# A change to a kernel

A Trainium2 kernel in Tile. Each change is traced through the code before it is run; then its result is given, and at the end why.

## The inputs

From the reference program:

~~~python
D_MODEL = 1024
BATCH = 1
SEQ = 512
DEPTH = 2
N_MIXERS = 2
D_FF = 2816
CONV_WIDTH = 3
MLSTM_HEADS = 4
MLSTM_QK_DIM = D_MODEL // 2 // MLSTM_HEADS
MLSTM_V_DIM = D_MODEL // MLSTM_HEADS
MLSTM_CHUNK = 64
MLSTM_IN_DIM = 2 * MLSTM_HEADS * MLSTM_QK_DIM + 2 * MLSTM_HEADS * MLSTM_V_DIM + 2 * MLSTM_HEADS
NORM_EPS = 1e-6
kernel_name = "hybrid_shortconv_mlstm_macaron"
_drawn_inputs = setup_inputs
def setup_inputs(seed: int = 0) -> dict:
    key = jax.random.key(seed)
    ks = jax.random.split(key, 20)
    D, F = D_MODEL, D_FF
    n_conv = (DEPTH + 1) // 2
    n_ml = DEPTH // 2
    nrm = lambda k, shape, scale: jax.random.normal(k, shape, jnp.float32) * scale
    forget_bias = jnp.linspace(3.0, 6.0, MLSTM_HEADS, dtype=jnp.float32)
    b_gates = jnp.concatenate([
        nrm(ks[10], (n_ml, MLSTM_HEADS), 0.1),
        forget_bias[None, :] + nrm(ks[11], (n_ml, MLSTM_HEADS), 0.1)], axis=-1)
    return {
        "x": nrm(ks[0], (BATCH, SEQ, D), 1.0),
        "norm_g": 1.0 + nrm(ks[1], (DEPTH, 3, D), 0.02),
        "ffn_w_gate": nrm(ks[2], (DEPTH, 2, D, F), D ** -0.5),
        "ffn_w_up": nrm(ks[3], (DEPTH, 2, D, F), D ** -0.5),
        "ffn_w_down": nrm(ks[4], (DEPTH, 2, F, D), F ** -0.5),
        "conv_w_in": nrm(ks[5], (n_conv, D, 3 * D), D ** -0.5),
        "conv_w": nrm(ks[6], (n_conv, CONV_WIDTH, D), CONV_WIDTH ** -0.5),
        "conv_w_out": nrm(ks[7], (n_conv, D, D), D ** -0.5),
        "mlstm_w_in": nrm(ks[8], (n_ml, D, MLSTM_IN_DIM), D ** -0.5),
        "mlstm_b_gates": b_gates,
        "mlstm_head_norm": 1.0 + nrm(ks[12], (n_ml, MLSTM_HEADS, MLSTM_V_DIM), 0.02),
        "mlstm_w_out": nrm(ks[9], (n_ml, D, D), D ** -0.5),
        "final_norm_g": 1.0 + nrm(ks[13], (D,), 0.02),
    }
def setup_inputs(seed=0):
    import zlib
    import numpy as np
    out = dict(_drawn_inputs(seed))
    spreads = {}
    factors = {}
    for name, (base, spread) in spreads.items():
        noise = np.random.default_rng([zlib.crc32(name.encode()), seed]).standard_normal(out[name].shape)
        drawn = base * np.exp(spread * noise) if base else spread * noise
        out[name] = __import__('jax').numpy.asarray(drawn.astype(out[name].dtype))
    for name, factor in factors.items():
        out[name] = (out[name] * factor).astype(out[name].dtype)
    return out
~~~

## The kernel

This version passes the check below. Parts that the changes do not touch are left out, as marked.

~~~python
from contextlib import ExitStack
import concourse.bass as bass
import concourse.tile as tile
from concourse import mybir
from concourse._compat import with_exitstack
F32 = mybir.dt.float32
F32R = mybir.dt.float32r
I32 = mybir.dt.int32
AF = mybir.ActivationFunctionType
ALU = mybir.AluOpType
P = 128
S = 512
NT = S // P
D = 1024
KD = D // P
FF = 2816
NF = FF // P
NH = 4
DQK = 128
DV = 256
EPS = 1e-6
CB = 8
VW = DV + 2
VP = (NH * DV + 8) // 3
C_G = 0
C_CW = 48
C_HN = 72
C_BG = 80
# ... lines 29 to 37 stand in the diff
    PSUM = bass.MemoryType.PSUM
# ... lines 39 to 46 stand in the diff
    mmp = ctx.enter_context(tc.tile_pool(name="mmp", bufs=6, space=PSUM))
    smp = ctx.enter_context(tc.tile_pool(name="smp", bufs=2, space=PSUM))
    prm = const.tile([P, C_END], F32, name="prm")
    ident = const.tile([P, P], F32, name="ident")
    tri = const.tile([P, P], F32, name="tri")
    ones = const.tile([P, P], F32, name="ones")
    avg = const.tile([P, 1], F32, name="avg")
    avgr = const.tile([P, P], F32R, name="avgr")
    def gcol(idx, d):
        return prm[:, C_G + idx * KD + d : C_G + idx * KD + d + 1]
# ... lines 57 to 103 stand in the diff
            fetch()
        return loaded[pos["chunk"]]
    def next_block():
        if pos["left"] == 0:
            pos["cur"] = next_chunk()
            pos["left"] = CB
        b = CB - pos["left"]
        pos["left"] -= 1
        wh, wl = pos["cur"]
        return wh[:, b * P : (b + 1) * P], wl[:, b * P : (b + 1) * P]
    def mm3(ps, lh, ll, rh, rl, first, last):
        nc.tensor.matmul(ps, lhsT=lh, rhs=rh, start=first, stop=False)
        nc.tensor.matmul(ps, lhsT=lh, rhs=rl, start=False, stop=False)
        nc.tensor.matmul(ps, lhsT=ll, rhs=rh, start=False, stop=last)
    def group(ps, hs, ls, n):
        for k in range(n):
            wh, wl = next_block()
            mm3(ps, wh, wl, hs[k], ls[k], k == 0, k == n - 1)
    def blk(name, p=P, n=S):
        return blkp.tile([P, 516], F32, tag="blk", name=name)[:p, :n]
    def split(src, name, n=S, p=P):
        h = blkp.tile([P, 516], F32R, tag="blk", name=f"{name}h")[:p, :n]
        l = blkp.tile([P, 516], F32R, tag="blk", name=f"{name}l")[:p, :n]
        nc.scalar.copy(h, src)
        nc.vector.tensor_tensor(l, src, f32(h), op=ALU.subtract)
        return h, l
    def rsqrt(y, t, xm, x, n=None):
# ... lines 131 to 133 left out
        nc.vector.tensor_scalar(
            y.bitcast(I32), t.bitcast(I32), -1.0, float(0x5F3759DF), op0=ALU.mult, op1=ALU.add
        )
        nc.vector.tensor_scalar_mul(xm, x, -0.5)
        for _ in range(3):
            nc.vector.tensor_tensor(t, y, y, op=ALU.mult)
            nc.vector.tensor_tensor(t, t, xm, op=ALU.mult)
            nc.vector.scalar_tensor_tensor(y, t, 1.5, y, op0=ALU.add, op1=ALU.mult)
    def rsqrt_small(x, n, name):
        y, t, xm = (
            sml.tile([P, n], F32, tag=f"rs_{k}", name=f"{name}_{k}") for k in "ytm"
        )
        rsqrt(y, t, xm, x)
        return y
    class Norm:
# ... lines 149 to 168 stand in the diff
            if d == 0:
                self.ss = sml.tile([P, S], F32, tag="ss", bufs=1, name=f"ss{self.idx}")
                if self.idx == 0:
                    nc.gpsimd.tensor_tensor(self.ss, h, h, op=ALU.mult)
                else:
                    nc.scalar.activation(self.ss, h, AF.Square)
            else:
                sq = tmp.tile([P, S], F32, tag="sq", name=f"sq{self.idx}_{d}")
                nc.scalar.activation(sq, h, AF.Square)
                eng = nc.gpsimd if self.idx == 0 else nc.vector
                eng.tensor_tensor(self.ss, self.ss, sq, op=ALU.add)
        def stats(self):
            n = self.idx
            sh = tmp.tile([P, S], F32R, tag="t1", name=f"sh{n}")
            sl = tmp.tile([P, S], F32R, tag="t2", name=f"sl{n}")
            nc.scalar.copy(sh, self.ss)
            nc.vector.tensor_tensor(sl, self.ss, f32(sh), op=ALU.subtract)
            ps = smp.tile([P, 512], F32, tag="sm", name=f"st{n}")
            nc.tensor.matmul(ps, lhsT=avgr, rhs=sh, start=True, stop=False)
            nc.tensor.matmul(ps, lhsT=avgr, rhs=sl, start=False, stop=True)
            self.rb = sml.tile([P, S], F32, tag="rb", bufs=1, name=f"rb{n}")
            t = tmp.tile([P, S], F32, tag="sq", name=f"rt{n}")
            xm = tmp.tile([P, S], F32, tag="sq", name=f"rx{n}")
            nc.vector.tensor_scalar_add(self.ss, ps, EPS)
            rsqrt(self.rb, t, xm, self.ss)
        def columns(self):
            ps = smp.tile([P, 512], F32, tag="sm", name="rcp")
            for t in range(NT):
                nc.tensor.matmul(
                    ps[:, t : t + 1], lhsT=self.rb[0:1, t * P : (t + 1) * P],
                    rhs=ones[0:1, 0:1], start=True, stop=True,
                )
            self.rcol = sml.tile([P, NT], F32, tag="rcol", bufs=1, name="rcol")
# ... lines 202 to 250 stand in the diff
        nc.sync.dma_start(gb, a["g_last"].rearrange("p (h c) -> p h c", h=2))
# ... lines 252 to 257 stand in the diff
                for j in range(0, P, 32):
                    nc.vector.transpose(
                        zt[j : j + 32, :, d * P + i : d * P + i + 32], r[i : i + 32, :, j : j + 32]
                    )
        def product(y, t, k, w):
            wh, wl = w
            kk = (k % 2) * W
# ... lines 265 to 271 stand in the diff
            zo = zg[:, t, :] if hf else o
            sq = tmp.tile([P, S], F32, tag="sq", name=f"fsq{hf}_{t}")
            n = W // 2 if hf else W
# ... lines 275 to 281 stand in the diff
            nc.vector.tensor_tensor(zo, o, gb[:, hf, :], op=ALU.mult)
            z[hf][t] = zo
            if hf == 0:
                nc.vector.tensor_scalar(
                    ss[:, t, 0:1], ss[:, t, 0:1], -0.5 / D, -0.5 * EPS, op0=ALU.mult, op1=ALU.add
                )
                if t == NT - 1:
                    nc.scalar.activation(warm, ss[:, t, 0:1], AF.Sqrt, scale=-2.0)
        def store(t):
            xm, y0, t1 = (
                sml.tile([P, 1], F32, tag=f"rl_{k}", name=f"rl{k}{t}") for k in "xyt"
            )
            for c in (1, 2):
                nc.vector.scalar_tensor_tensor(
                    xm, ss[:, t, c : c + 1], -0.5 / D, ss[:, t, 0:1] if c == 1 else xm,
                    op0=ALU.mult, op1=ALU.add,
                )
            nc.scalar.activation(y0, xm, AF.Sqrt, scale=-2.0)
            nc.vector.reciprocal(y0, y0)
            nc.vector.scalar_tensor_tensor(t1, y0, xm, y0, op0=ALU.mult, op1=ALU.mult)
            nc.vector.scalar_tensor_tensor(y0, t1, 1.5, y0, op0=ALU.add, op1=ALU.mult)
            nc.scalar.activation(z[0][t], z[0][t], AF.Copy, scale=y0)
            nc.vector.tensor_scalar_mul(z[1][t], z[1][t], y0)
            for hf in (1, 0):
                (nc.scalar if hf == 0 else nc.sync).dma_start(
                    out[t * P : (t + 1) * P, hf * W : (hf + 1) * W], z[hf][t]
                )
# ... lines 309 to 321 stand in the diff
        late = [next_chunk() for _ in range(LATE)]
        for t in range(NT):
            for k in range(NF - 2 * LATE, NF):
                product(Y[t], t, k, late[k // 2 - NF // 2])
            gather(1, t, Y[t])
            store(t)
    def conv_mixer(norm, nxt):
        ph, pl = [None] * KD, [None] * KD
        def epilogue(i, C, H, B):
            w = lambda k: prm[:, C_CW + k * KD + i : C_CW + k * KD + i + 1]
            c1 = tmp.tile([P, S], F32, tag="t1", name=f"cc_{i}")
            h1 = tmp.tile([P, S], F32, tag="t2", name=f"ch_{i}")
            u = blkp.tile([P, 516], F32, tag="blk", name=f"cu_{i}")
            nc.vector.memset(u[:, 0:2], 0.0)
            nc.vector.tensor_tensor(c1, C, norm.rb, op=ALU.mult)
            nc.vector.tensor_tensor(h1, H, norm.rb, op=ALU.mult)
            nc.vector.tensor_tensor(u[:, 2 : 2 + S], c1, h1, op=ALU.mult)
            nc.vector.tensor_scalar_mul(c1, u[:, 0:S], w(0))
            for k in (1, 2):
                nc.vector.scalar_tensor_tensor(
                    c1, u[:, k : k + S], w(k), c1, op0=ALU.mult, op1=ALU.add
                )
            nc.vector.tensor_tensor(h1, B, norm.rb, op=ALU.mult)
            nc.vector.tensor_tensor(h1, h1, c1, op=ALU.mult)
            ph[i], pl[i] = split(h1, f"cp_{i}")
        for i in range(KD):
            C = psum(f"C_{i}")
            group(C, norm.xh, norm.xl, KD)
            H = psum(f"H_{i}")
            group(H, norm.xh, norm.xl, KD)
            if i == 0:
                norm.stats()
            B = psum(f"B_{i}")
            group(B, norm.xh, norm.xl, KD)
            epilogue(i, C, H, B)
        for d in range(KD):
            Y = psum(f"CY_{d}")
            group(Y, ph, pl, KD)
            nc.vector.tensor_tensor(res[d], Y, res[d], op=ALU.add)
            nxt(d)
    def mlstm_mixer(norm, nxt):
        xh, xl = norm.xh, norm.xl
        sig = [None] * 8
        ph, pl = [None] * 8, [None] * 8
        vh = [blkp.tile([P, 2, VW], F32R, tag="blk", name=f"vh{n}") for n in range(2 * NT)]
        vl = [blkp.tile([P, 2, VW], F32R, tag="blk", name=f"vl{n}") for n in range(2 * NT)]
# ... lines 368 to 371 left out
        def values(piece):
            V = [psum(f"V{piece}_{t}") for t in range(NT)]
            for c in range(4):
                wh, wl = next_chunk()
                if piece == 0 and c == 2:
                    norm.stats()
                for t in range(NT):
                    ts = slice(t * P, (t + 1) * P)
# ... lines 380 to 387 left out
        def values_out(piece, V):
            for t in range(NT):
                r = norm.rcol[:, t : t + 1]
                lo = piece * VP - 8
                for hd in range(NH):
# ... lines 393 to 396 left out
                    n, cs = (hd // 2) * NT + t, slice(b - hd * DV, e - hd * DV)
# ... lines 398 to 402 left out
        def osig(*ii):
            fins = []
            for i in ii:
                O = psum(f"O_{i}")
# ... lines 407 to 411 left out
                o1 = tmp.tile([P, S], F32, tag="t1", name=f"o1_{i}")
# ... lines 413 to 418 left out
        norm.columns()
        z = sml.tile([P, NT, 8], F32, tag="z", bufs=1, name="z")
        for t in range(NT):
            nc.vector.scalar_tensor_tensor(
                z[:, t, :], V0[t][:, 0:8], norm.rcol[:, t : t + 1], prm[:, C_BG : C_BG + 8],
                op0=ALU.mult, op1=ALU.add,
# ... lines 425 to 427 left out
        zi, zf = z[:, :, 0:NH], z[:, :, NH : 2 * NH]
        def sm16(name):
            return sml.tile([P, NT, NH], F32, tag=name, bufs=1, name=name)
        e, q, lf, s2 = sm16("lg_e"), sm16("lg_q"), sm16("lg_f"), sm16("lg_s")
        nc.vector.scalar_tensor_tensor(e, zf, -1.0, zf, op0=ALU.mult, op1=ALU.max)
        nc.scalar.activation(e, e, AF.Exp, scale=-1.0)
        nc.vector.tensor_scalar_add(q, e, 2.0)
        nc.vector.reciprocal(q, q)
        nc.vector.tensor_tensor(e, e, q, op=ALU.mult)
        nc.vector.tensor_tensor(s2, e, e, op=ALU.mult)
        nc.vector.tensor_scalar(q, s2, 2.0 / 17.0, 2.0 / 15.0, op0=ALU.mult, op1=ALU.add)
        for c in (13, 11, 9, 7, 5, 3):
            nc.vector.tensor_tensor(q, q, s2, op=ALU.mult)
            nc.vector.tensor_scalar_add(q, q, 2.0 / c)
        nc.vector.tensor_tensor(q, q, s2, op=ALU.mult)
        nc.vector.scalar_tensor_tensor(q, q, 2.0, e, op0=ALU.add, op1=ALU.mult)
        nc.vector.scalar_tensor_tensor(lf, zf, 0.0, q, op0=ALU.min, op1=ALU.subtract)
        Mx = cols = sel = ar = mr = None
        def gate_rows():
            nonlocal Mx, sel, ar, mr
            rows = {}
            for nm, src in (("ig", zi), ("lfr", lf)):
                rp = smp.tile([P, 512], F32, tag="sm", name=f"rp_{nm}")
                for t in range(NT):
                    nc.tensor.matmul(
                        rp[0:NH, t * P : (t + 1) * P], lhsT=src[:, t, :], rhs=ident,
                        start=True, stop=True,
                    )
                rows[nm] = blk(nm, NH)
                nc.scalar.copy(rows[nm], rp[0:NH, :])
            ig, lfr = rows["ig"], rows["lfr"]
            Fc, ar, Mx, mr, row1 = (blk(x, NH) for x in ("Fc", "ar", "Mx", "mr", "row1"))
            nc.gpsimd.memset(row1, 1.0)
            sel = blkp.tile([P, 516], F32R, tag="blk", name="sel")[:NH, :S]
            sel = sel.rearrange("p (h c) -> p h c", h=NH)
            for h in range(NH):
                nc.gpsimd.affine_select(
                    out=sel[:, h, :], in_=ones[0:NH, :], compare_op=ALU.is_equal, fill=0.0,
                    base=-h, pattern=[[0, P]], channel_multiplier=1,
                )
            nc.vector.tensor_tensor_scan(Fc, row1, lfr, 0.0, op0=ALU.mult, op1=ALU.add)
            nc.vector.tensor_tensor(ar, ig, Fc, op=ALU.subtract)
            nc.vector.tensor_tensor_scan(Mx, ar, ar, 0.0, op0=ALU.max, op1=ALU.max)
            nc.vector.tensor_tensor_scan(mr, lfr, ig, 0.0, op0=ALU.add, op1=ALU.max)
            nc.scalar.activation(mr, mr, AF.Exp, scale=-1.0)
            Mx = split(Mx, "Mx", p=NH)
        def gate_columns():
            nonlocal cols
            cp = smp.tile([P, 512], F32, tag="sm", name="cp")
            for n, src in enumerate((ar, mr)):
                for t in range(NT):
                    c0 = n * 16 + t * NH
                    nc.tensor.matmul(
                        cp[:, c0 : c0 + NH], lhsT=src[:, t * P : (t + 1) * P],
                        rhs=ident[0:NH, 0:NH], start=True, stop=True,
                    )
            cols = sml.tile([P, 2, NT, NH], F32, tag="cols", bufs=1, name="cols")
            nc.vector.tensor_copy(
                cols, cp[:, :32].rearrange("p (n t h) -> p n t h", n=2, h=NH)
            )
        def qk(hd, between=None):
            o = []
            for nm, sc in (("q", 1.0), ("k", DQK ** -0.5)):
                Q = psum(f"{nm}{hd}")
                group(Q, xh, xl, KD)
                if nm == "q" and between:
                    between()
                q1 = tmp.tile([P, S], F32, tag="t2", name=f"{nm}s{hd}")
                nc.vector.scalar_tensor_tensor(
                    q1, Q, sc, norm.rb, op0=ALU.mult, op1=ALU.mult
                )
                o.append(split(q1, f"{nm}{hd}"))
            return o
        def scores(hd, qs):
            (qh, ql), (kh, kl) = qs
            mb = smp.tile([P, 512], F32, tag="sm", name=f"mb{hd}")
            nc.tensor.matmul(mb, lhsT=sel[:, hd, :], rhs=Mx[0], start=True, stop=False)
            nc.tensor.matmul(mb, lhsT=sel[:, hd, :], rhs=Mx[1], start=False, stop=True)
            mbs = blk(f"mbs{hd}")
            nc.scalar.copy(mbs, mb)
            big = [
                [blkp.tile([P, 516], F32R, tag="blk", name=f"P{x}{hd}_{n}") for n in range(3)]
                for x in "hl"
            ]
            where = [(0, 0), (1, 0), (2, 0), (1, 384)]
            PT = []
            for j in range(NT):
                n = S - j * P
                js = slice(j * P, (j + 1) * P)
                ps = psum(f"S{hd}_{j}")[:, :n]
                mm3(ps, kh[:, js], kl[:, js], qh[:, j * P :], ql[:, j * P :], True, True)
                w = tmp.tile([P, S], F32, tag="t1", name=f"w{hd}_{j}")[:, :n]
                nc.vector.tensor_scalar(
                    w, mbs[:, j * P :], cols[:, 0, j, hd : hd + 1], 0.0,
                    op0=ALU.subtract, op1=ALU.max,
                )
                nc.scalar.activation(w, w, AF.Exp, scale=-1.0)
                nc.vector.tensor_tensor(w[:, :P], w[:, :P], tri, op=ALU.mult)
                nc.vector.tensor_tensor(w, ps, w, op=ALU.mult)
                b, c0 = where[j]
                h, l = big[0][b][:, c0 : c0 + n], big[1][b][:, c0 : c0 + n]
                nc.scalar.copy(h, w)
                nc.vector.tensor_tensor(l, w, f32(h), op=ALU.subtract)
                PT.append((h, l))
            return PT
        def attend(hd, PT):
            hf, hh = hd // 2, hd % 2
            ss = sml.tile([P, NT], F32, tag="hss", name=f"hss{hd}")
            hq = []
            for i in range(NT):
                ps = psum(f"N{hd}_{i}")
                for j in range(i + 1):
                    cs = slice((i - j) * P, (i - j + 1) * P)
                    mm3(
                        ps[:, :VW], PT[j][0][:, cs], PT[j][1][:, cs],
                        vh[hf * NT + j][:, hh, :], vl[hf * NT + j][:, hh, :], j == 0, j == i,
                    )
                dn = sml.tile([P, 1], F32, tag="dn", name=f"dn{hd}_{i}")
                den = ps[:, DV : DV + 1]
# ... lines 547 to 555 left out
                sq = tmp.tile([P, S], F32, tag="sq", name=f"hsq{hd}_{i}")
# ... lines 557 to 566 left out
        def turn(hd, hq):
            for c in range(2):
                vc = hd * 2 + c
                tp = smp.tile([P, 512], F32, tag="sm", name=f"T{hd}_{c}")
                for i in range(NT):
                    nc.tensor.transpose(
                        out=tp[:, i * P : (i + 1) * P],
                        in_=hq[i][:, c * P : (c + 1) * P],
                        identity=ident,
                    )
                o = tmp.tile([P, S], F32, tag="t2", name=f"ho{hd}_{c}")
                nc.vector.scalar_tensor_tensor(
                    o, tp, prm[:, C_HN + vc : C_HN + vc + 1], sig[vc],
                    op0=ALU.mult, op1=ALU.mult,
                )
                ph[vc], pl[vc] = split(o, f"mp{vc}")
# ... lines 583 to 606 left out
        def out_part(Y, blocks, ks):
            for k in ks:
                wh, wl = blocks[k]
# ... lines 610 to 617 left out
        for d in range(KD):
            if d == 0:
                Y = Y0
                out_part(Y, b0, range(6, 8))
            elif d == 1:
                Y = Y1
                out_part(Y, b1, range(6, 8))
            else:
                Y = psum(f"MY_{d}")
                group(Y, ph, pl, KD)
            nc.vector.tensor_tensor(res[d], Y, res[d], op=ALU.add)
            nxt(d)
    res = []
    for d in range(KD):
        r = resp.tile([P, S], F32, tag="res", name=f"res{d}")
        res.append(r)
    nc.vector.memset(ones, 1.0)
    nc.vector.memset(avg, 1.0 / D)
    nc.vector.memset(f32(avgr), 1.0 / D)
# ... lines 637 to 646 left out
    warm = sml.tile([P, 1], F32, tag="warm", bufs=1, name="warm")
    nc.scalar.activation(warm, ones[:, 0:1], AF.Silu)
    wps = smp.tile([P, 512], F32, tag="sm", name="wps")
    for _ in range(WARM):
        nc.tensor.matmul(wps[:, :P], lhsT=avgr, rhs=avgr, start=True, stop=True)
    for step in START:
        if isinstance(step, int):
            nc.sync.dma_start(res[step], a["xT"][step])
        else:
# ... lines 656 to 671 stand in the diff
    mlstm_w_in, mlstm_b_gates, mlstm_head_norm, mlstm_w_out, final_norm_g,
):
    import numpy as np
    import concourse.bacc as bacc
    from concourse.bass_utils import run_bass_kernel_spmd
    def c(t):
# ... lines 678 to 688 stand in the diff
    mw = np.asarray(mlstm_w_in)[0]
    mv = np.concatenate([mw[:, 3072:3080], mw[:, 1024:2048]], axis=1)
    mv = mv.reshape(4, 2, P, 3, VP).transpose(3, 0, 2, 1, 4)
    prm = np.concatenate(
        [
            np.asarray(norm_g).reshape(6 * KD, P).T,
            np.asarray(conv_w)[0].reshape(3 * KD, P).T,
            np.asarray(mlstm_head_norm)[0].reshape(8, P).T,
            np.broadcast_to(np.asarray(mlstm_b_gates)[0][None, :], (P, 8)),
# ... lines 698 to 711 stand in the diff
        "m_qk": cols(mw[:, 0:1024], 8),
        "m_v": c(mv).reshape(3, 4, P, 2 * VP),
        "m_o": cols(mw[:, 2048:3072], 8),
        "m_out": cols(np.asarray(mlstm_w_out)[0], KD),
    }
    nc = bacc.Bacc("TRN2", target_bir_lowering=False, num_devices=1)
    arrays, aps = {}, {}
    for name, arr in ins.items():
        arrays[f"in_{name}"] = arr
        aps[name] = nc.dram_tensor(
            f"in_{name}", arr.shape, mybir.dt.from_np(arr.dtype), kind="ExternalInput"
        ).ap()
    out = nc.dram_tensor("out_y", (S, D), F32, kind="ExternalOutput").ap()
    with tile.TileContext(nc) as tc:
        trunk_kernel(tc, aps, out)
    r = run_bass_kernel_spmd(nc, [arrays], core_ids=[0])
    return np.ascontiguousarray(np.asarray(r.results[0]["out_y"]).reshape(1, S, D))
~~~

## The check

Each version is built for the chip and then run in the instruction-level simulator with its race detector on. The run must end, and the outputs must be finite and agree with the reference within bounds. A version can fail by a data race, a semaphore race, a deadlock, NaN or inf, wrong values, a read of memory that it has not written, or a refusal by the build. The simulator fills memory that was never written with NaN and refuses most reads of bytes that still belong to an earlier tile. Tile gives a tile its slot at its first write; tiles of one tag take their slots in the order in which the code first writes them, while other ready work may be reordered; a deadlock over slots is found when the kernel is built.

## Change 1, to the kernel above

~~~diff
--- before.py
+++ after.py
@@ -29,9 +29,13 @@
 C_END = 88
 WARM = 18
 START = [
-    0, (0, 0), (1, 0), 1, (2, 0), (3, 0), 2, 3,
-    (0, 1), (1, 1), 4, (2, 1), (3, 1), 5, 6, 7,
+    0, (0, 0), (1, 0), 1, (0, 1), (1, 1), 2, 3,
+    (2, 0), (3, 0), 4, 5, (2, 1), (3, 1), 6, 7,
 ]
+NU = NF // 2
+GROUPS = ((0, 6), (6, NU))
+HT = S // 2
+KH = KD // 2
 @with_exitstack
 def trunk_kernel(ctx: ExitStack, tc: tile.TileContext, a: dict, out: bass.AP):
     nc = tc.nc
@@ -39,8 +43,8 @@
     const = ctx.enter_context(tc.tile_pool(name="const", bufs=1))
     resp = ctx.enter_context(tc.tile_pool(name="resp", bufs=KD))
     xp = ctx.enter_context(tc.tile_pool(name="xp", bufs=1))
-    blkp = ctx.enter_context(tc.tile_pool(name="blkp", bufs=45))
-    rawp = ctx.enter_context(tc.tile_pool(name="rawp", bufs=4))
+    blkp = ctx.enter_context(tc.tile_pool(name="blkp", bufs=43))
+    rawp = ctx.enter_context(tc.tile_pool(name="rawp", bufs=1))
     wp = ctx.enter_context(tc.tile_pool(name="wp", bufs=4))
     tmp = ctx.enter_context(tc.tile_pool(name="tmp", bufs=2))
     sml = ctx.enter_context(tc.tile_pool(name="sml", bufs=2))
@@ -57,47 +61,97 @@
     def f32(t):
         return t.bitcast(F32)
     stream = []
+    def plain(ap):
+        stream.append((None, [ap]))
+    def fast_unit(l, j, u, last):
+        b11, b12, b21, b22 = (a["w_gu"][l, j, u, n] for n in range(4))
+        x, y = ("x", l, j, u), ("y", l, j, u)
+        first_of_group = u in [g[0] for g in GROUPS] or (l, j, u) == (0, 0, 1)
+        stream.append((x, [b22, b12]))
+        stream.append((y, [b11]))
+        if first_of_group:
+            plain(b21)
+        else:
+            plain(a["w_gu"][l, j, u - 1, 3])
+        stream.append((x, [b11]))
+        if not first_of_group:
+            plain(b21)
+        stream.append((y, [b12]))
+        stream.append((x, [b21]))
+        if last:
+            plain(b22)
     for l in range(2):
         for j in range(2):
-            for f in range(NF):
-                stream.append(a["w_gate"][l, j, f])
-                stream.append(a["w_up"][l, j, f])
-            for c in range(NF):
-                stream.append(a["w_last"][c] if (l, j) == (1, 1) else a["w_down"][l, j, c])
+            for g, (u0, u1) in enumerate(GROUPS):
+                for u in range(u0, u1):
+                    if (l, j, u) == (0, 0, 0):
+                        for n in range(4):
+                            plain(a["w_gu"][l, j, u, n])
+                    else:
+                        fast_unit(l, j, u, u == u1 - 1)
+                if (l, j, g) == (1, 1, 1):
+                    for c in range(2 * (u1 - u0)):
+                        plain(a["w_last"][c])
+                else:
+                    for c in range(2 * u0, 2 * u1):
+                        plain(a["w_down"][l, j, c])
             if j == 0 and l == 0:
                 for i in range(KD):
                     for part in (1, 2, 0):
-                        stream.append((a["c_in"][i, part]))
+                        plain((a["c_in"][i, part]))
                 for d in range(KD):
-                    stream.append((a["c_out"][d]))
+                    plain((a["c_out"][d]))
             if j == 0 and l == 1:
                 O = lambda *ii: [a["m_o"][i] for i in ii]
                 QK = lambda h: [a["m_qk"][h], a["m_qk"][4 + h]]
                 V = lambda p: [a["m_v"][p, c] for c in range(4)]
-                stream += V(0) + O(0, 1) + QK(0) + QK(1) + QK(2) + V(1)
-                stream += O(2, 3) + V(2) + QK(3) + O(4, 5) + O(6, 7)
+                for ap in (
+                    V(0) + O(0, 1) + QK(0) + QK(1) + QK(2) + V(1)
+                    + O(2, 3) + V(2) + QK(3) + O(4, 5) + O(6, 7)
+                ):
+                    plain(ap)
                 for d in range(KD):
-                    stream.append(a["m_out"][d])
+                    plain(a["m_out"][d])
     loaded = []
-    pos = {"chunk": -1, "left": 0}
+    pos = {"chunk": -1, "left": 0, "plain": 0}
     LOOK = 3
+    RAW = {"rx": 1, "ry":1, "rz": 2}
+    chains = {}
+    def raw_tile(tag, n):
+        return rawp.tile([P, CB * P], F32, tag=tag, bufs=RAW[tag], name=f"{tag}{n}")
     def fetch():
         n = len(loaded)
-        w = stream[n].shape[-1]
-        raw = rawp.tile([P, CB * P], F32, tag="raw", name=f"raw{n}")[:, :w]
+        key, aps = stream[n]
+        w = aps[0].shape[-1]
+        if key is None:
+            near = any(k is not None for k, _ in stream[max(0, n - 5) : n + 6])
+            if near:
+                tag = "rz"
+            else:
+                tag = ("rz", "rx", "rz", "rx", "ry")[pos["plain"] % 5]
+                pos["plain"] += 1
+            raw = raw_tile(tag, n)[:, :w]
+            nc.sync.dma_start(raw, aps[0])
+        else:
+            if key not in chains:
+                chains[key] = raw_tile("r" + key[0], n)
+                nc.sync.dma_start(chains[key], aps[0])
+                aps = aps[1:]
+            raw = chains[key]
+            for ap in aps:
+                nc.gpsimd.dma_start(raw, ap, accum_op=ALU.add)
         wh = wp.tile([P, CB * P], F32R, tag="wh", name=f"wh{n}")[:, :w]
         wl = wp.tile([P, CB * P], F32R, tag="wl", name=f"wl{n}")[:, :w]
-        nc.sync.dma_start(raw, stream[n])
         nc.scalar.copy(wh, raw)
         nc.vector.tensor_tensor(wl, raw, f32(wh), op=ALU.subtract)
         loaded.append((wh, wl))
     first = {}
     def fetch_half(n, hf):
         if hf == 0:
-            first[n] = rawp.tile([P, CB * P], F32, tag="raw", name=f"raw{n}")
+            first[n] = raw_tile(("rx", "rx", "rz", "rz")[n], n)
         hs = slice(hf * S, hf * S + S)
         first[n, hf] = first[n][:, hs]
-        nc.sync.dma_start(first[n, hf], stream[n][:, hs])
+        nc.sync.dma_start(first[n, hf], stream[n][1][0][:, hs])
     def next_chunk():
         pos["chunk"] += 1
         while len(loaded) < min(len(stream), pos["chunk"] + 1 + LOOK):
@@ -149,20 +203,85 @@
         def __init__(self, idx):
             self.idx = idx
             self.xh, self.xl = [None] * KD, [None] * KD
+            self.xg = [None] * KD
             self.ss = None
+            self.sp = {}
+        def operands(self):
+            self.xhl = [xp.tile([P, KD, S], F32R, tag=f"x{x}", name=f"x{x}{self.idx}") for x in "hl"]
         def scaled(self, d):
             h = res[d]
             g = gcol(self.idx, d)
             if d == 0:
-                self.xhl = [xp.tile([P, KD, S], F32R, tag=f"x{x}", name=f"x{x}{self.idx}") for x in "hl"]
+                self.operands()
             xh, xl = (x[:, d, :] for x in self.xhl)
             nc.scalar.activation(xh, h, AF.Copy, scale=g)
             nc.vector.scalar_tensor_tensor(
                 xl, h, g, f32(xh), op0=ALU.mult, op1=ALU.subtract
             )
             self.xh[d], self.xl[d] = xh, xl
+        def gained(self, d):
+            self.xg[d] = blk(f"xg{self.idx}_{d}")
+            nc.scalar.activation(
+                self.xg[d], res[d], AF.Copy, scale=gcol(self.idx, d)
+            )
+        def kept(self, d, n=S):
+            if d == 0:
+                self.operands()
+            xh, xl = (x[:, d, :n] for x in self.xhl)
+            nc.scalar.copy(xh, self.xg[d][:, :n])
+            nc.vector.tensor_tensor(xl, self.xg[d][:, :n], f32(xh), op=ALU.subtract)
+            self.xh[d], self.xl[d] = xh, xl
+        def pair(self, kb, which):
+            if (kb, which) not in self.sp:
+                self.sp[kb, which] = [
+                    blkp.tile([P, 516], F32R, tag="blk", name=f"s{which}{x}{self.idx}_{kb}")[:, :S]
+                    .rearrange("p (a t) -> p a t", a=2)
+                    for x in "hl"
+                ]
+            return self.sp[kb, which]
+        def between_tokens(self, kb):
+            x = self.xg[kb]
+            s = tmp.tile([P, S], F32, tag="sq", name=f"s3_{self.idx}_{kb}")[:, :HT]
+            nc.vector.tensor_tensor(s, x[:, :HT], x[:, HT:], op=ALU.subtract)
+            h, l = (t[:, 1, :] for t in self.pair(kb, 1))
+            nc.scalar.copy(h, s)
+            nc.vector.tensor_tensor(l, s, f32(h), op=ALU.subtract)
+        def between_features(self, kb):
+            x, y = self.xg[kb], self.xg[kb + KH]
+            s = tmp.tile([P, S], F32, tag="t1", name=f"s5_{self.idx}_{kb}")
+            s = s.rearrange("p (a t) -> p a t", a=2)
+            q = tmp.tile([P, S], F32, tag="t2", name=f"s4_{self.idx}_{kb}")[:, :HT]
+            nc.vector.tensor_tensor(s[:, 0, :], y[:, HT:], x[:, HT:], op=ALU.subtract)
+            nc.vector.scalar_tensor_tensor(
+                s[:, 1, :], s[:, 0, :], -1.0, x[:, :HT], op0=ALU.mult, op1=ALU.subtract
+            )
+            nc.vector.scalar_tensor_tensor(
+                q, s[:, 1, :], -1.0, y[:, :HT], op0=ALU.mult, op1=ALU.subtract
+            )
+            h, l = self.pair(kb, 0)
+            nc.scalar.copy(h, s)
+            nc.vector.tensor_tensor(l, s, f32(h), op=ALU.subtract)
+            h, l = (t[:, 0, :] for t in self.pair(kb, 1))
+            nc.scalar.copy(h, q)
+            nc.vector.tensor_tensor(l, q, f32(h), op=ALU.subtract)
+        def operand(self, name, kb):
+            if name in ("11", "12", "22"):
+                d = kb + (name[1] == "2") * KH
+                ts = slice(HT, S) if name[0] == "2" else slice(0, HT)
+                return [x[:, d, ts] for x in self.xhl]
+            which, n = {"s5": (0, 0), "s2": (0, 1), "s4": (1, 0), "s3": (1, 1)}[name]
+            return [t[:, n, :] for t in self.pair(kb, which)]
         def feed(self, d):
             self.scaled(d)
+            self.square(d)
+        def feed_fast(self, d):
+            self.gained(d)
+            if d < KH:
+                self.kept(d, HT)
+                self.between_tokens(d)
+            else:
+                self.kept(d)
+                self.between_features(d - KH)
             self.square(d)
         def square(self, d):
             h = res[d]
@@ -202,49 +321,116 @@
             nc.vector.tensor_copy(self.rcol, ps[:, :NT])
     def psum(name):
         return mmp.tile([P, 512], F32, tag="mm", name=name)
+    def fast_product(ps, norm, name, first=False, last=False):
+        wh, wl = next_chunk()
+        for kb in range(KH):
+            xh, xl = norm.operand(name, kb)
+            for f in range(2):
+                o = ps[:, f * HT : (f + 1) * HT]
+                c = slice((kb * 2 + f) * P, (kb * 2 + f + 1) * P)
+                st = first and kb == 0 and f == 0
+                en = last and kb == KH - 1
+                nc.tensor.matmul(o, lhsT=wh[:, c], rhs=xh, start=st, stop=False, skip_group_check=True)
+                nc.tensor.matmul(o, lhsT=wh[:, c], rhs=xl, start=False, stop=False, skip_group_check=True)
+                nc.tensor.matmul(o, lhsT=wl[:, c], rhs=xh, start=False, stop=en, skip_group_check=True)
     def ffn(tag, norm, nxt):
         ph, pl = [None] * NF, [None] * NF
-        def epilogue(f, G, U):
-            gs = tmp.tile([P, S], F32, tag="t1", name=f"gs{tag}_{f}")
-            us = tmp.tile([P, S], F32, tag="t2", name=f"us{tag}_{f}")
-            nc.vector.tensor_tensor(gs, G, norm.rb, op=ALU.mult)
-            nc.scalar.activation(gs, gs, AF.Silu)
-            nc.vector.tensor_tensor(us, U, norm.rb, op=ALU.mult)
-            nc.vector.tensor_tensor(us, us, gs, op=ALU.mult)
-            ph[f], pl[f] = split(us, f"p{tag}_{f}")
-        f0 = 0
-        if tag == "a":
-            ps = [psum(f"{x}a_{f}") for f in range(2) for x in "GU"]
+        def two(t):
+            return t.rearrange("p (f t) -> p f t", f=2)
+        def rb(n):
+            return norm.rb[:, None, n * HT : (n + 1) * HT].to_broadcast([P, 2, HT])
+        def tok(pt, n):
+            return pt[:, :, n * HT : (n + 1) * HT]
+        def late(u, A, g1, pt):
+            fast_product(A, norm, "s4", last=True)
+            nc.vector.scalar_tensor_tensor(
+                tok(pt, 0), two(A), -1.0, two(g1), op0=ALU.mult, op1=ALU.mult
+            )
+            for f in range(2):
+                ph[2 * u + f], pl[2 * u + f] = split(pt[:, f, :], f"p{tag}_{2 * u + f}")
+        def gate(g, n):
+            nc.vector.tensor_tensor(two(g), two(g), rb(n), op=ALU.mult)
+            nc.scalar.activation(g, g, AF.Silu)
+        def unit(u, pend, stats):
+            B = psum(f"B{tag}_{u}")
+            fast_product(B, norm, "s3", first=True)
+            p7 = tmp.tile([P, S], F32, tag="sq", name=f"p7{tag}_{u}")
+            nc.scalar.copy(p7, B)
+            A = psum(f"A{tag}_{u}")
+            fast_product(A, norm, "11", first=True)
+            s1 = tmp.tile([P, S], F32, tag="t1", name=f"s1{tag}_{u}")
+            nc.scalar.copy(s1, A)
+            C = psum(f"C{tag}_{u}")
+            def with12():
+                fast_product(C, norm, "12", first=True, last=True)
+                nc.vector.tensor_tensor(s1, C, s1, op=ALU.add)
+            def with2():
+                u2 = tmp.tile([P, S], F32, tag="t2", name=f"u2{tag}_{u}")
+                fast_product(A, norm, "s2")
+                nc.scalar.copy(u2, A)
+                return u2
+            if pend:
+                late(*pend)
+                u2 = with2()
+                with12()
+            else:
+                with12()
+                u2 = with2()
+            if stats:
+                norm.stats()
+            gate(s1, 0)
+            fast_product(A, norm, "s5")
+            nc.vector.scalar_tensor_tensor(p7, A, -1.0, p7, op0=ALU.mult, op1=ALU.subtract)
+            fast_product(B, norm, "22", last=True)
+            nc.vector.tensor_tensor(u2, B, u2, op=ALU.add)
+            gate(u2, 1)
+            pt = sml.tile([P, 2, S], F32, tag="pt", bufs=1, name=f"pt{tag}_{u}")
+            nc.vector.tensor_tensor(tok(pt, 1), two(p7), two(u2), op=ALU.mult)
+            return u, A, s1, pt
+        def first_unit():
+            ps = [psum(f"{x}a_{f}") for x in "GU" for f in range(2)]
             for k in range(KD):
                 for n in range(4):
-                    wh, wl = (w[:, (k % 4) * P : (k % 4 + 1) * P] for w in first[n, k // 4])
+                    w = first[2 * (k // KH) + n // 2, k % KH // 2]
+                    c = (k % 2 * 2 + n % 2) * P
+                    wh, wl = (x[:, c : c + P] for x in w)
                     mm3(ps[n], wh, wl, norm.xh[k], norm.xl[k], k == 0, k == KD - 1)
                 if k == 5:
+                    for kb in range(KH):
+                        norm.between_tokens(kb)
                     for d in range(KD):
                         norm.square(d)
                     norm.stats()
-            epilogue(0, ps[0], ps[1])
-            epilogue(1, ps[2], ps[3])
-            f0 = 2
-        for f in range(f0, NF):
-            G = psum(f"G{tag}_{f}")
-            group(G, norm.xh, norm.xl, KD)
-            U = psum(f"U{tag}_{f}")
-            group(U, norm.xh, norm.xl, KD)
-            if f == 0:
-                norm.stats()
-            epilogue(f, G, U)
-        if nxt is None:
-            finish(ph, pl)
-            return
-        for d in range(KD):
-            Y = psum(f"Y{tag}_{d}")
-            group(Y, ph, pl, NF)
-            nc.vector.scalar_tensor_tensor(
-                res[d], Y, 0.5, res[d], op0=ALU.mult, op1=ALU.add
-            )
-            nxt(d)
-    def finish(ph, pl):
+            for f in range(2):
+                G, U = ps[f], ps[2 + f]
+                gs = tmp.tile([P, S], F32, tag="t1", name=f"gs{tag}_{f}")
+                us = tmp.tile([P, S], F32, tag="t2", name=f"us{tag}_{f}")
+                nc.vector.tensor_tensor(gs, G, norm.rb, op=ALU.mult)
+                nc.scalar.activation(gs, gs, AF.Silu)
+                nc.vector.tensor_tensor(us, U, gs, op=ALU.mult)
+                ph[f], pl[f] = split(us, f"p{tag}_{f}")
+            for kb in range(KH):
+                norm.between_features(kb)
+        for g, (u0, u1) in enumerate(GROUPS):
+            pend = None
+            for u in range(u0, u1):
+                if tag == "a" and u == 0:
+                    first_unit()
+                else:
+                    pend = unit(u, pend, u == 0)
+            late(*pend)
+            if nxt is None and g == 1:
+                finish(norm, ph, pl, 2 * u0)
+                return
+            for d in range(KD):
+                Y = psum(f"Y{tag}{g}_{d}")
+                group(Y, ph[2 * u0 : 2 * u1], pl[2 * u0 : 2 * u1], 2 * (u1 - u0))
+                y = tmp.tile([P, S], F32, tag="t1", name=f"y{tag}{g}_{d}")
+                nc.vector.scalar_tensor_tensor(y, Y, 0.5, norm.rb, op0=ALU.mult, op1=ALU.mult)
+                nc.vector.tensor_tensor(res[d], y, res[d], op=ALU.add)
+                if g == 1:
+                    nxt(d)
+    def finish(norm, ph, pl, k0):
         W = D // 2
         xl = xp.tile([P, KD, W], F32, tag="xl", name="gz")
         gb, zg = xl[:, 0:2, :], xl[:, 2 : 2 + NT, :]
@@ -252,6 +438,9 @@
         zt = xp.tile([P, NT, D], F32, tag="xh", name="z")
         z = [[zt[:, t, hf * W : (hf + 1) * W] for t in range(NT)] for hf in range(2)]
         ss = sml.tile([P, NT, 3], F32, tag="fss", bufs=1, name="fss")
+        norm.columns()
+        half = sml.tile([P, NT], F32, tag="half", bufs=1, name="half")
+        nc.vector.tensor_scalar_mul(half, norm.rcol, 0.5)
         def turn(d):
             r = res[d].rearrange("p (t c) -> p t c", t=NT)
             for i in range(0, P, 32):
@@ -265,7 +454,7 @@
             ts = slice(t * P, (t + 1) * P)
             mm3(
                 y, ph[k][:, ts], pl[k][:, ts], wh[:, kk : kk + W], wl[:, kk : kk + W],
-                k == 0, k == NF - 1,
+                k == k0, k == NF - 1,
             )
         def gather(hf, t, y):
             o = z[hf][t]
@@ -275,7 +464,7 @@
             for c in range(0, W, n):
                 cs = slice(c, c + n)
                 nc.vector.scalar_tensor_tensor(
-                    o[:, cs], y[:, cs], 0.5, o[:, cs], op0=ALU.mult, op1=ALU.add
+                    o[:, cs], y[:, cs], half[:, t : t + 1], o[:, cs], op0=ALU.mult, op1=ALU.add
                 )
                 q = hf + (c > 0)
                 nc.scalar.activation(sq[:, cs], o[:, cs], AF.Square, accum_out=ss[:, t, q : q + 1])
@@ -309,13 +498,13 @@
         for hf in range(2):
             Y = [psum(f"Yl{hf}_{t}") for t in range(NT)]
             LATE = 4 if hf else 0
-            for c in range(NF // 2 - LATE):
+            for c in range(k0 // 2, NF // 2 - LATE):
                 w = next_chunk()
                 for k in (2 * c, 2 * c + 1):
                     for t in range(NT):
                         product(Y[t], t, k, w)
-                    if hf == 0 and 2 <= k < 2 + KD:
-                        turn(k - 2)
+                    if hf == 0 and k0 + 2 <= k < k0 + 2 + KD:
+                        turn(k - k0 - 2)
             if hf == 0:
                 for t in range(NT):
                     gather(0, t, Y[t])
@@ -656,16 +845,17 @@
             fetch_half(*step)
     for step in START:
         if isinstance(step, int):
-            n[0].scaled(step)
+            n[0].gained(step)
+            n[0].kept(step)
         else:
             first[step] = split(first[step], "fw{}{}".format(*step))
     loaded += [None] * 4
     pos["chunk"] = 3
     ffn("a", n[0], n[1].feed)
-    conv_mixer(n[1], n[2].feed)
-    ffn("b", n[2], n[3].feed)
+    conv_mixer(n[1], n[2].feed_fast)
+    ffn("b", n[2], n[3].feed_fast)
     ffn("c", n[3], n[4].feed)
-    mlstm_mixer(n[4], n[5].feed)
+    mlstm_mixer(n[4], n[5].feed_fast)
     ffn("d", n[5], None)
 def kernel(
     x, norm_g, ffn_w_gate, ffn_w_up, ffn_w_down, conv_w_in, conv_w, conv_w_out,
@@ -678,11 +868,14 @@
         return np.ascontiguousarray(t, dtype=np.float32)
     def cols(w, n):
         return c(np.asarray(w).reshape(KD, P, n, P).transpose(2, 1, 0, 3)).reshape(n, P, CB * P)
-    def ups(w):
-        w = np.asarray(w).reshape(2, 2, KD, P, NF, P)
-        return c(w.transpose(0, 1, 4, 3, 2, 5)).reshape(2, 2, NF, P, CB * P)
+    def quarters(w):
+        w = np.asarray(w).reshape(2, 2, 2, KH, P, NU, 2, P)
+        return w.transpose(0, 1, 5, 2, 4, 3, 6, 7).reshape(2, 2, NU, 2, P, CB * P)
     def downs(w):
         w = np.asarray(w).reshape(2, 2, NF, P, KD, P).transpose(0, 1, 4, 2, 3, 5)
+        w = np.concatenate(
+            [w[:, :, :, 2 * u0 : 2 * u1].reshape(2, 2, -1, P, P) for u0, u1 in GROUPS], axis=2
+        )
         w = w.reshape(2, 2, NF, CB, P, P).transpose(0, 1, 2, 4, 3, 5)
         return c(w).reshape(2, 2, NF, P, CB * P)
     cin = np.asarray(conv_w_in)[0].reshape(KD, P, 3, KD, P).transpose(3, 2, 1, 0, 4)
@@ -698,14 +891,16 @@
         ],
         axis=1,
     )
-    wl = np.asarray(ffn_w_down)[1, 1].reshape(NF // 2, 2, P, 2, D // 2).transpose(3, 0, 2, 1, 4)
+    NL = NU - GROUPS[1][0]
+    wl = np.asarray(ffn_w_down)[1, 1, -NL * 2 * P :]
+    wl = wl.reshape(NL, 2, P, 2, D // 2).transpose(3, 0, 2, 1, 4)
+    gate, up = quarters(ffn_w_gate), quarters(ffn_w_up)
     ins = {
         "xT": c(np.asarray(x)[0].T).reshape(KD, P, S),
         "prm": c(prm),
-        "w_gate": ups(ffn_w_gate),
-        "w_up": ups(ffn_w_up),
+        "w_gu": c(np.stack([gate, up], axis=4)).reshape(2, 2, NU, 4, P, CB * P),
         "w_down": downs(ffn_w_down),
-        "w_last": c(wl).reshape(NF, P, D),
+        "w_last": c(wl).reshape(2 * NL, P, D),
         "g_last": c(np.broadcast_to(np.asarray(final_norm_g)[None, :], (P, D))),
         "c_in": c(cin).reshape(KD, 3, P, CB * P),
         "c_out": cols(np.asarray(conv_w_out)[0], KD),
~~~

### Trace

1. Hunks in order.
- `START` is reordered, and `NU`=11, `GROUPS`=((0,6),(6,11)), `HT`=256 and `KH`=4 are added.
- `blkp` goes from 45 to 43 slots. `rawp` now has tags rx (1), ry (1) and rz (2).
- The stream holds (key, [aps]). `fetch` gains chain tiles that grow by accumulating DMAs.
- `Norm` gains `gained`, `kept`, `pair`, `between_tokens`, `between_features`, `operand` and `feed_fast`. These use blk, sq, t1, t2 and xh/xl.
- `fast_product`, `unit`, `late` and `first_unit` are added. They use mm banks and tags sq, t1, t2 and the new `pt` (bufs=1).
- Down products go in two groups, scaled by `norm.rb`. `finish` takes `norm` and `k0`, with a new tile `half`.
- The host side adds `quarters`, a grouped `downs`, and a shorter `w_last`.

2. Host layout. `quarters` gives [2,2,NU,khalf,P,(kb,f,col)]. The stack at axis 4 makes n = 2*khalf + (gate, up), so b11 is gate low, b12 up low, b21 gate high and b22 up high. The slice `(kb * 2 + f) * P` matches, and the width is 4*2*128=1024. In `first_unit`, k=5 takes n=2+n//2, half 5%4//2=0, column (1*2+f)*128, which is kb=1. That is right.

3. Is the stream in step with the consumers? A group's first unit has x(b22+b12), y(b11), b21, x+b11, y+b12, x+b21. The code without `pend` uses s3, 11, with12 (b21), with2, s5, 22, which is the same order. With `pend` it runs s3, 11, late (previous b22), with2, with12, s5, 22. This matches the `not first_of_group` branch. Unit 1 of "a" has `pend` None and is marked by `(l, j, u) == (0, 0, 1)`. The last unit's `plain(b22)` meets `late(*pend)`.

4. Algebra. From the code, s5=a22-a21, s2=a21-a22-a11, s4=-s2-a12 and s3=a11-a21. After s5, A = a11b11 + s2(b11+b12+b22) + s5(b11+b12) = -a11b12 - a11b22 + (a21-a22)b22. Then -A - s3(b22+b12) = a21b12+a22b22, which is up for the second tokens. B+u2 = a21b11+a22b21, the second tokens' gate. `late` makes A = -a11b12-a12b22, and the -1.0 corrects the sign. The factor `rb` left off the up side returns in `y = Y*0.5*rb` and in `half`. Values are sound.

5. PSUM flags. `st` is true only at kb=0, f=0. By the Trainium skill's PSUM page, that clears bits for the whole bank, so f=1's first matmul finds clear bits and overwrites. Later products into A and B carry no start and add. ACT and DVE reads between them are ordered by Tile. Live banks are the previous A, plus B, A and C: 4 of 6.

6. Accumulating DMAs. They are issued with `nc.gpsimd.dma_start(raw, ap, accum_op=ALU.add)`, the queue the DMA page requires for accumulation. Both sides are fp32 and the destination is SBUF. Two consecutive adds to one tile, and the read by `nc.scalar.copy(wh, raw)` before the next add, are overlaps on one tile that Tile's tracked dependencies order. The next unit's x chain starts after the old x's last use in stream order, so one rx slot serves.

7. Space. Two blk slots fewer save 2*516*4=4128 bytes. `pt` adds 2*512*4=4096 and `half` 16, together 4112. Raw stays four slots of 4096. At plain 32-byte rounding the saving is 4160 against 4128. No net growth appears.

8. Blk slots. Group 0 keeps 12*2=24 product tiles plus 4*2*2=16 pair tiles, which is 40 of 43. At the start there are 16 fw, 8 xg and 8 s3 tiles, 32 in all, and 4 products bring 36. `between_features` comes after the fw readers are issued. During `feed_fast` in "b", group 1 holds 20 while xg and the new pairs reach at most 20+5+10 near d=4, and later xg tiles are released as pairs grow. This closes by the count.

9. `tmp` slots have bufs=2 per tag. Take `unit(0, None, True)` in ffn "b". `p7 = tmp.tile([P, S], F32, tag="sq", ...)` is written by `nc.scalar.copy(p7, B)`. s1 holds a t1 slot, and u2 a t2 slot. Then `if stats: norm.stats()` runs. Its sh takes the second t1 slot and sl the second t2 slot, and both end at the two matmuls. That part fits.

10. The same call also makes `t = tmp.tile(..., tag="sq", name=f"rt{n}")` and `xm = tmp.tile(..., tag="sq", name=f"rx{n}")`. Are three sq tiles alive together?
- p7 is read after stats by `scalar_tensor_tensor(p7, A, -1.0, p7, ...)` and last by `tensor_tensor(tok(pt, 1), two(p7), two(u2), ...)`.
- t is read by the integer `tensor_scalar` into y, before `tensor_scalar_mul(xm, x, -0.5)`, and again in the loop `tensor_tensor(t, t, xm, ...)`. So t stays live while xm is live.
- Slots: p7 has one and rt the other. The first write of rx must then wait for p7 or rt to be released.

11. Can either release come first? rt is released only after the loop, which reads xm. p7's last read takes u2 after `gate(u2, 1)`, which multiplies by `norm.rb`. `rb` is final only after the loop, which needs xm. Both possible releases therefore depend on the write of rx, and reordering of ready work does not help. Lines 131 to 133 are left out, but the printed reads of t and xm suffice.

12. Is the branch reached? In "a", unit 1 gets `u == 0` false, and `first_unit` runs stats with no p7 alive, so it passes. "b", "c" and "d" all begin with u=0, and `pend` None and `stats` true. No other call gives n[2] its statistics. The removed ffn kept G and U in PSUM at stats time and had no sq tile alive, so this pressure is new.

13. Other places. `norm.columns()` in `finish` reads rb before any successor. `pt` with one slot is reused after the previous unit's `late`, which lies before this unit's first pt write. `downs` regroups chunks as 12 blocks per d, then 10, which gives 12 chunks and 10 chunks, equal to 2*u0..2*u1. `w_last` has 5 chunks per half, matching `range(k0 // 2, ...)` with LATE=4 leaving one.

14. Weighing. Algebra, stream, banks and blk counts hold. The one fault is the sq tag: p7, rt and rx are needed together over two slots in the first unit of "b", on every schedule. Slot cycles surface when the kernel is built, so the forecast is a deadlock found there.

Verdict before the run: it deadlocks (chance of passing: 4 in 100).

### Result

The version deadlocked.

~~~text
DeadlockException: Deadlock detected!
Tile rx1_129 (needed by I-130, InstDMACopy from kernel.py::154) is waiting for a slot of tag 'rx' of pool 'rawp' (bufs=1); all of that tag's slots are held by rx0_127.
Tile rz6_458 (needed by I-459, InstDMACopy from kernel.py::134) is waiting for a slot of tag 'rz' of pool 'rawp' (bufs=2); all of that tag's slots are held by rz2_136, rz3_138.
Tile ry11_593 (needed by I-594, InstDMACopy from kernel.py::138) is waiting for a slot of tag 'ry' of pool 'rawp' (bufs=1); all of that tag's slots are held by ry5_452.
If the tiles on a line above must be live at the same time, raise bufs= for their tag or give some of them another tag.
  line 920, in kernel: with tile.TileContext(nc) as tc:
~~~

## Trying a fix

`fetch_half` gives halves-loaded chunks 0 and 1 the tag `rx`, which has one slot. `rx1` can be written by (1, 0) only once `rx0` is released, and `rx0` is read last by the split of (0, 1). That split's `blk` tiles come after those of (1, 0), which read `rx1`: a cycle. `rz6` and `ry11` wait behind it, since `rz2`, `rz3` and `ry5` are unread. The new tag tuple set it off. `RAW` has four slots and startup holds four tiles, so chunk 1 belongs on the idle `ry`. Steps 9 to 12 name a later cycle not yet reached by this build: `p7`, `rt` and `rx` of `stats` on two `sq` slots. Moving that `rx` to `t2` lets it follow `sl`, released by the statistics matmuls.

~~~diff
--- before.py
+++ after.py
@@ -149,5 +149,5 @@
     def fetch_half(n, hf):
         if hf == 0:
-            first[n] = raw_tile(("rx", "rx", "rz", "rz")[n], n)
+            first[n] = raw_tile(("rx", "ry", "rz", "rz")[n], n)
         hs = slice(hf * S, hf * S + S)
         first[n, hf] = first[n][:, hs]
@@ -308,5 +308,5 @@
             self.rb = sml.tile([P, S], F32, tag="rb", bufs=1, name=f"rb{n}")
             t = tmp.tile([P, S], F32, tag="sq", name=f"rt{n}")
-            xm = tmp.tile([P, S], F32, tag="sq", name=f"rx{n}")
+            xm = tmp.tile([P, S], F32, tag="t2", name=f"rx{n}")
             nc.vector.tensor_scalar_add(self.ss, ps, EPS)
             rsqrt(self.rb, t, xm, self.ss)
~~~

Startup now has one slot for each of its four raw tiles, and the chains reuse them after the splits. In `unit`, `sq` holds `p7` and `rt`, while `t2` holds `u2` and first `sl`, then `rx`; nothing that frees `sl` needs `rx`. No space is added. The remaining risk is a third fault behind these two, in the accumulating DMA chains or the `blk` counts near 40 of 43, though both recount well. Chance of passing: 80 in 100.

The patched version passed the check.

The run confirms that the two tag edits together pass; no run tested the `rx` move in `stats` alone, and the patched version was not run on a chip. The first edit cures the start-up cycle. The load of `ry5` now waits for chunk 1's splits. In `stats`, moving `rt` to "t1" instead would serve as well, since `sh` is also released by the matmuls.

## Why change 1 failed

Two rules decide the case, both stated with the check: a tile takes its slot at its first write, and tiles of one tag are first written in code order. Before the change the four start-up tiles shared the tag "raw" with four slots, so no start-up tile had to wait for another.

The second cycle, on "sq", follows from the slot rule too: a tile cannot be first written while every slot of its tag is held by tiles whose last reads depend on that write. Before the change `G` and `U` stayed in PSUM during `stats`, and nothing else held "sq".

On a chip. The build stops while the instructions are being ordered, so no program exists and nothing reaches a chip.

The trace in hindsight. The outcome was forecast, but by another cause: steps 9 to 12 decided on the "sq" tag, which the message does not list.

Step 6 is false where it says "so one rx slot serves". It tested only the chains, while `fetch_half` fills two `rx` tiles in alternating halves. Step 14 is false where it says "The one fault is the sq tag": the start-up cycle is met first. Step 8 is false where it says "at most 20+5+10 near d=4": at d=6 three `xg` tiles and 14 pair tiles stand beside the 20 products, 37 in all, which still fits the 43 slots.

The "sq" cycle in the first unit of "b" follows from the printed reads, but no run shows it alone; the patched version lacks it. With both cycles removed, the patched version passes, which bears out the verdicts of steps 3, 4 and 8 on stream, algebra and "blk" slots.

To carry over. When a shared tile tag is split into tags with fewer slots, list every user of each new tag, start-up code included. For tiles filled and read in halves, check whether a second tile is first written before the first tile's last read, and whether that read's output stands behind the output of the second tile's readers in another tag's order.
